# A change to a kernel

A Trainium2 kernel in Tile. Each change is traced through the code before it is run; then its result is given, and at the end why.

## The inputs

From the reference program:

~~~python
D_MODEL = 1024
BATCH = 1
SEQ = 256
DEPTH = 2
D_MIX = D_MODEL
SB_WIDTH = D_MIX // 2
CONV_WIDTH = D_MIX - SB_WIDTH
SB_HEAD_DIM = 64
SB_HEADS = SB_WIDTH // SB_HEAD_DIM
CONV_K = 3
Q_BLOCK = 128
D_FF = 7 * D_MODEL // 2
N_EXPERTS = 8
TOP_K = 2
D_PLE = 256
N_DENSE = (DEPTH + 1) // 2
N_MOE = DEPTH // 2
D_IN_PROJ = 3 * SB_WIDTH + 3 * CONV_WIDTH
EPS = 1e-6
kernel_name = "hybrid_stickbreak_shortconv_moe_ple"
_drawn_inputs = setup_inputs
def setup_inputs(seed: int = 0) -> dict:
    key = jax.random.key(seed)
    ks = jax.random.split(key, 24)
    def nrm(k, shape, scale):
        return jax.random.normal(k, shape, jnp.float32) * scale
    def gain(k, shape):
        return 1.0 + 0.02 * jax.random.normal(k, shape, jnp.float32)
    return {
        "x": nrm(ks[0], (BATCH, SEQ, D_MODEL), 1.0),
        "p": nrm(ks[1], (DEPTH, BATCH, SEQ, D_PLE), 1.0),
        "mix_norm_g": gain(ks[2], (DEPTH, D_MODEL)),
        "w_in": nrm(ks[3], (DEPTH, D_MODEL, D_IN_PROJ), D_MODEL ** -0.5),
        "q_norm_g": gain(ks[4], (DEPTH, SB_HEAD_DIM)),
        "k_norm_g": gain(ks[5], (DEPTH, SB_HEAD_DIM)),
        "conv_w": nrm(ks[6], (DEPTH, CONV_K, CONV_WIDTH), CONV_K ** -0.5),
        "conv_b": nrm(ks[7], (DEPTH, CONV_WIDTH), 0.02),
        "attn_out_g": gain(ks[8], (DEPTH, SB_WIDTH)),
        "conv_out_g": gain(ks[9], (DEPTH, CONV_WIDTH)),
        "w_o": nrm(ks[10], (DEPTH, D_MIX, D_MODEL), D_MIX ** -0.5),
        "ffn_norm_g": gain(ks[11], (DEPTH, D_MODEL)),
        "dense_w1": nrm(ks[12], (N_DENSE, D_MODEL, D_FF), D_MODEL ** -0.5),
        "dense_w3": nrm(ks[13], (N_DENSE, D_MODEL, D_FF), D_MODEL ** -0.5),
        "dense_w2": nrm(ks[14], (N_DENSE, D_FF, D_MODEL), D_FF ** -0.5),
        "router_w": nrm(ks[15], (N_MOE, D_MODEL, N_EXPERTS), D_MODEL ** -0.5),
        "moe_w1": nrm(ks[16], (N_MOE, N_EXPERTS, D_MODEL, D_FF), D_MODEL ** -0.5),
        "moe_w3": nrm(ks[17], (N_MOE, N_EXPERTS, D_MODEL, D_FF), D_MODEL ** -0.5),
        "moe_w2": nrm(ks[18], (N_MOE, N_EXPERTS, D_FF, D_MODEL), D_FF ** -0.5),
        "ple_norm_g": gain(ks[19], (DEPTH, D_MODEL)),
        "ple_gate_w": nrm(ks[20], (DEPTH, D_MODEL, D_MODEL), D_MODEL ** -0.5),
        "ple_proj_w": nrm(ks[21], (DEPTH, D_PLE, D_MODEL), D_PLE ** -0.5),
    }
def setup_inputs(seed=0):
    import zlib
    import numpy as np
    out = dict(_drawn_inputs(seed))
    spreads = {}
    factors = {'q_norm_g': 3.925,
     'k_norm_g': 7.594,
     'attn_out_g': 2.98,
     'conv_out_g': 2.71,
     'ple_norm_g': 29.512,
     'ffn_norm_g': 3.111}
    for name, (base, spread) in spreads.items():
        noise = np.random.default_rng([zlib.crc32(name.encode()), seed]).standard_normal(out[name].shape)
        drawn = base * np.exp(spread * noise) if base else spread * noise
        out[name] = __import__('jax').numpy.asarray(drawn.astype(out[name].dtype))
    for name, factor in factors.items():
        out[name] = (out[name] * factor).astype(out[name].dtype)
    return out
~~~

## The kernel

This version passes the check below. Parts that the changes do not touch are left out, as marked.

~~~python
from contextlib import ExitStack
import concourse.bass as bass
import concourse.tile as tile
from concourse import mybir
from concourse._compat import with_exitstack
F32 = mybir.dt.float32
BF16 = mybir.dt.bfloat16
F32R = mybir.dt.float32r
I32 = mybir.dt.int32
AF = mybir.ActivationFunctionType
ALU = mybir.AluOpType
AX = mybir.AxisListType
PSUM = bass.MemoryType.PSUM
P = 128
D = 1024
S = 256
NT = S // P
KD = D // P
NE = 8
NH = 8
DH = 64
NB = 7
PART = 1024
NPART = 5
LOADS = 13
EMB = 2
SPB = 2
EPS = 1e-6
G_MIX, G_FFN, G_PLE = 0, 16, 32
G_ATT, G_CONV = 48, 56
C_W, C_B = 64, 88
G_Q, G_K = 96, 98
ROUTER = 100
NPAR = 164
C_ID, C_LT, C_IOTA, C_E = 0, 128, 256, 384
NCONST = 448
@with_exitstack
def trunk(ctx: ExitStack, tc: tile.TileContext, a, out):
    nc = tc.nc
    pool = lambda name, bufs=1, **k: ctx.enter_context(tc.tile_pool(name=name, bufs=bufs, **k))
    const = pool("const")
    state = pool("state")
    rawp = pool("rawp", 14)
    wp = pool("wp", NPART)
    xp = pool("xp", 1)
    small = pool("small", 2)
    junkp = pool("junkp", 1)
    acc = pool("acc", 4, space=PSUM)
    mm = pool("mm", 2, space=PSUM)
    tp = pool("tp", 2, space=PSUM)
    tc.keep_in_program_order(nc.scalar.preload_act_table_set("natural_log_exp_and_others"))
    par = const.tile([P, NPAR], F32, name="par")
    nc.sync.dma_start(par, a["par"])
    cst = const.tile([P, NCONST], F32, name="cst")
# ... lines 55 to 58 left out
    mhalf = const.tile([P, 8], F32, name="mhalf")
    nc.vector.memset(mhalf, -0.5)
    gtr = const.tile([P, P], F32R, name="gtr")
    onesr = const.tile([P, P], F32R, name="onesr")
    one1 = const.tile([P, 1], F32, name="one1")
    nc.vector.memset(one1, 1.0)
    gqk = const.tile([P, 2], F32, name="gqk")
    nc.vector.scalar_tensor_tensor(gqk, par[:, G_Q:G_Q + 2], 0.125, par[:, G_K:G_K + 2],
                                   op0=ALU.mult, op1=ALU.mult)
    h = [state.tile([P, D], F32, name=f"h{t}") for t in range(NT)]
    def load(src, w=2048, n=1):
        raw = rawp.tile([P, w], F32, tag="raw", name="raw")
        for i in range(n):
            cs = slice(i * w // n, (i + 1) * w // n)
            nc.sync.dma_start(raw[:, cs], src[:, cs])
        return raw
    def split(raw, w=PART, pieces=1, eng=nc.vector):
        wh = wp.tile([P, w], F32R, tag="wh", name="wh")
        wl = wp.tile([P, w], F32R, tag="wl", name="wl")
        n = w // pieces
        for i in range(pieces):
            cs = slice(i * n, (i + 1) * n)
            nc.scalar.copy(wh[:, cs], raw[:, cs])
            eng.tensor_sub(wl[:, cs], raw[:, cs], wh[:, cs].bitcast(F32))
        return wh, wl
    def emb(l):
        return [(a["pT"][l].rearrange("p k s -> p (k s)"), S), (a["w_p"][l], D)]
    plan = []
    for l in range(2):
# ... lines 88 to 98 left out
    for i, x in enumerate(plan):
        if isinstance(x, list):
            flat += x[:4] + late
            late = x[4:]
            if i + 1 == len(plan) or not isinstance(plan[i + 1], list):
                flat += late
                late = []
        else:
            flat.append(x)
    plan = flat
    parts = [(x, c) for x in plan for c in range(-(-x[0].shape[-1] // PART))]
    ready = []
    raws = {}
    used = [0]
    pieces = [2]
    ahead = [NPART]
    def loads(upto):
        for i in range(len(ready), min(upto, len(parts))):
            (src, n), c = parts[i]
            if i not in raws:
                w = src.shape[-1]
                raw = load(src, w, 2 if i < 4 else 1)
                for j in range(-(-w // PART)):
                    raws[i + j] = raw[:, j * PART:min(w, (j + 1) * PART)]
    def prepare(upto, eng=nc.vector):
        loads(upto)
        while len(ready) < min(upto, len(parts)):
            i = len(ready)
            n = parts[i][0][1]
            raw = raws.pop(i)
            ready.append([x.rearrange("p (k n) -> p k n", n=n) for x in split(raw, raw.shape[-1], pieces[0], eng)])
    def weights(src=None, n=None, once=False, keep=0):
        if src is not None:
            width = src.shape[-1]
            raw = load(src, width)
            pw = min(width, PART)
            p = [[x.rearrange("p (k n) -> p k n", n=n) for x in split(raw[:, c:c + pw], pw)]
                 for c in range(0, width, pw)]
        else:
            (src, n), _ = parts[used[0]]
            i0, m = used[0], -(-src.shape[-1] // PART)
            used[0] += m
# ... lines 141 to 145 left out
        def at(k):
            c = k // kp
            if once and c not in seen:
                seen.add(c)
                if c:
                    prepare(i0 + c + ahead[0])
            return [x[:, k % kp, :] for x in p[c]]
        return at
    def mm3(ps, lh, ll, rh, rl, start, stop):
        nc.tensor.matmul(ps, ll, rh, start=start, stop=False)
        nc.tensor.matmul(ps, lh, rl, start=False, stop=False)
        nc.tensor.matmul(ps, lh, rh, start=False, stop=stop)
    def rstd(dst, ss, n):
        ms = small.tile(list(ss.shape), F32, tag="ms", name="ms")
        nc.vector.tensor_scalar(ms, ss, 1.0 / n, EPS, op0=ALU.mult, op1=ALU.add)
        nc.gpsimd.tensor_tensor(dst, ms, mhalf[:, 0:ss.shape[-1]], op=ALU.pow)
    class TokenRstd:
        def __init__(self, src=None):
            self.src = src or h
            self.ss = small.tile([P, 2, NT], F32, tag="ss", name="ss")
            self.r = None
        def part(self, n):
            for t in range(NT):
                junk = junkp.tile([P, 512], BF16, tag="junk", name="junk")
                nc.scalar.activation(junk, self.src[t][:, n * 512:(n + 1) * 512], AF.Square,
                                     accum_out=self.ss[:, n, t:t + 1])
        def done(self):
            nc.vector.tensor_add(self.ss[:, 0, :], self.ss[:, 0, :], self.ss[:, 1, :])
            self.r = small.tile([P, NT], F32, tag="r", name="r")
            rstd(self.r, self.ss[:, 0, :], D)
    def scaled_split(dh, dl, src, g):
        nc.scalar.activation(dh, src, AF.Identity, scale=g)
        nc.vector.scalar_tensor_tensor(dl, src, g, dh.bitcast(F32), op0=ALU.mult, op1=ALU.subtract)
    def x_tiles(raw=False):
        return [rawp.tile([P, KD, S], F32R, tag="raw", name=n) if raw else xp.tile([P, KD, S], F32R, tag=n, name=n)
                for n in ("xh", "xl")]
    class Transposed:
        def __init__(self, g0, other=(mm, "mm"), raw=False, src=None):
            self.g0, self.other, self.src = g0, other, src or h
            self.h, self.l = x_tiles(raw)
            self.rs = TokenRstd(self.src)
        def step(self, k):
            pts = []
            for kk, (pl, tag) in enumerate(((tp, "t"), self.other)):
                pts.append(pl.tile([P, 512], F32, tag=tag, name="pt"))
                for t in range(NT):
                    nc.tensor.transpose(pts[kk][:, t * P:(t + 1) * P],
                                        self.src[t][:, (k + kk) * P:(k + kk + 1) * P], ident)
            for kk in range(2):
                scaled_split(self.h[:, k + kk, :], self.l[:, k + kk, :], pts[kk][:, 0:S],
                             par[:, self.g0 + k + kk:self.g0 + k + kk + 1])
        def rest(self):
            self.step(4)
            self.step(6)
            if ahead[0] < NPART:
                ahead[0] = NPART
                prepare(used[0] - 2 + NPART)
            self.rs.part(0)
            self.rs.part(1)
            self.rs.done()
    def run(chunks, between=()):
        between = dict(between)
        for i, c in enumerate(chunks):
            c()
            for f in between.get(i, ()):
                f()
    def gemm_tokens(xh, xl, k0s, pss, done, srcs=None, first=False, final=False):
        chunks = []
        held = {}
        def chunk(i, t, ks=range(4)):
            if t == 0 and 0 in ks:
                held[i] = weights(*((srcs[i], 512) if srcs is not None else ()))
            if i == 0 and t == 0 and 0 in ks:
                held["ps"] = pss()
            ts = slice(t * P, (t + 1) * P)
            for k in ks:
                kk = k0s[i] + k
                mm3(held["ps"][t], xh[:, kk, ts], xl[:, kk, ts], *held[i](k),
                    start=(i == 0 and k == 0), stop=(i == len(k0s) - 1 and k == 3))
            if i == len(k0s) - 1 and 3 in ks:
                done(t, held["ps"][t])
        def halves(i, t):
            if i == 0:
                held["c"] = [held["ps"][t], *pss(1)]
            for c in range(2):
                cs = slice(c * S, (c + 1) * S)
                ps = held["c"][c][:, 0:S]
                for k in range(4):
                    kk = k0s[i] + k
                    mm3(ps, xh[:, kk, t * P:(t + 1) * P], xl[:, kk, t * P:(t + 1) * P], *[x[:, cs] for x in held[i](k)],
                        start=(i == 0 and k == 0), stop=(i == len(k0s) - 1 and k == 3))
                if i == len(k0s) - 1:
                    done(t, [ps, ps], (c,))
        def both(i):
            for k in range(4):
                for t in range(NT):
                    chunk(i, t, (k,))
        for i in range(len(k0s)):
            if i == 0 and first:
                chunks += [lambda: both(0), lambda: None]
                continue
            for t in range(NT):
                f = halves if final and t == NT - 1 else chunk
                chunks.append(lambda i=i, t=t, f=f: f(i, t))
        return chunks
    def banks(name, pl=acc, tag="acc"):
        return lambda n=NT: [pl.tile([P, 512], F32, tag=tag, name=name) for _ in range(n)]
    def mixer(l, xt, after):
        with tc.tile_pool(name="att", bufs=2) as ap, tc.tile_pool(name="att1", bufs=1) as a1:
            if l == 0:
                xh, xl = x_tiles()
                rs = TokenRstd()
                xsq = rawp.tile([P, KD, S], F32, tag="raw", name="xsq")
                raw = rawp.tile([P, 4, 512], F32, tag="raw", name="raw")
                xr = rawp.tile([P, KD, S], F32, tag="raw", name="xr")
                ready.extend([wp.tile([P, 2, 512], F32R, tag=n, name=n) for n in ("wh", "wl")] for _ in range(2))
# ... lines 262 to 266 left out
                for k in range(KD):
                    scaled_split(xh[:, k, :], xl[:, k, :], xr[:, k, :], par[:, G_MIX + k:G_MIX + k + 1])
                    if k < 4:
                        wh, wl = [x[:, k % 2, :] for x in ready[k // 2]]
                        nc.scalar.copy(wh, raw[:, k, :])
                        nc.vector.tensor_sub(wl, raw[:, k, :], wh.bitcast(F32))
                    nc.gpsimd.tensor_mul(xsq[:, k, :], xr[:, k, :], xr[:, k, :])
# ... lines 274 to 278 left out
            qk = rawp.tile([P, 2, 4, S], F32, tag="raw", name="qk")
            qT, kT = qk[:, 0], qk[:, 1]
            vg = {}
            def v_g():
                if not vg:
                    t = rawp.tile([P, 2, 1024], F32, tag="raw", name="vg")
                    vg["v"] = t[:, 0].rearrange("p (t d) -> p t d", t=NT)
                    vg["g"] = t[:, 1].rearrange("p (c s) -> p c s", c=4)
                return vg["v"], vg["g"]
            qn = rawp.tile([P, 2 * NT, 512], F32, tag="raw", name="qn")
            def tokens_in():
                pq = tp.tile([P, 512], F32, tag="t", name="pq")
                for t in range(NT):
                    nc.tensor.matmul(pq[:, t:t + 1], xsq[:, 0, t * P:(t + 1) * P], one1, start=True, stop=True)
                rs.r = small.tile([P, NT], F32, tag="r", name="r")
                rstd(rs.r, pq[:, 0:NT], D)
                nc.sync.dma_start(cst, a["cst"])
            def consts():
                gt = rawp.tile([P, P], F32, tag="raw", name="gt")
                nc.sync.dma_start(gt, a["gt"])
                nc.gpsimd.tensor_copy(gtr, gt)
                nc.gpsimd.tensor_copy(onesr, one1.broadcast_to([P, P]))
            def load_h():
                for t in range(NT):
                    nc.sync.dma_start(h[t], a["x"][t])
            def qkv_done(j):
                def done(t, ps):
# ... lines 306 to 311 left out
                    s8 = small.tile([P, NH], F32, tag="s8", name="s8")
                    nc.vector.reduce_sum(s8, n.rearrange("p (a d) -> p a d", d=DH), axis=AX.X)
                    r8 = small.tile([P, NH], F32, tag="r8", name="r8")
# ... lines 315 to 320 left out
            def head_T(j, t):
                def go():
                    pt = tp.tile([P, 512], F32, tag="t", name="pt")
                    n = qn[:, j * NT + t, :]
                    for c in range(4):
                        nc.tensor.transpose(pt[:, c * P:(c + 1) * P], n[:, c * P:(c + 1) * P], ident)
                    pv = pt.rearrange("p (c q) -> p c q", q=P)
                    if j == 0:
                        nc.vector.tensor_copy(qT[:, :, t * P:(t + 1) * P], pv)
                    else:
                        nc.scalar.activation(kT[:, :, t * P:(t + 1) * P], pv, AF.Identity, scale=gqk[:, l:l + 1])
                return go
            rbc = a1.tile([P, S], F32, tag="rbc", name="rbc")
            r2bc = a1.tile([P, S], F32, tag="r2bc", name="r2bc")
            def spread():
                rb = a1.tile([P, NT, P], F32, tag="bs", name="rb")
                prb = tp.tile([P, 512], F32, tag="t", name="prb")
                for t in range(NT):
                    nc.vector.tensor_scalar(rb[:, t, :], onesr.bitcast(F32), rs.r[:, t:t + 1], None, op0=ALU.mult)
                    nc.tensor.matmul(prb[:, t * P:(t + 1) * P], rb[:, t, :], ident, start=True, stop=True)
                nc.scalar.copy(rbc, prb[:, 0:S])
                nc.scalar.activation(r2bc, prb[:, 0:S], AF.Square)
            mh, ml = x_tiles(True)
            sqs = [a1.tile([P, S], F32, tag=f"sqs{i}", name="sqs") for i in range(2)]
            def mixed(i, k, src):
                gcol = (G_ATT, G_CONV)[i] + l * 4 + k
                scaled_split(mh[:, i * 4 + k, :], ml[:, i * 4 + k, :], src, par[:, gcol:gcol + 1])
                if k == 0:
                    nc.scalar.activation(sqs[i], src, AF.Square)
                else:
                    sq = ap.tile([P, S], F32, tag="sqk", name="sqk", bufs=1)
                    nc.scalar.activation(sq, src, AF.Square)
                    nc.gpsimd.tensor_add(sqs[i], sqs[i], sq)
            mask = lt.rearrange("p (o q) -> p o q", o=1).broadcast_to([P, 2, P])
            hd = {}
            def scores(i):
                hp, hs = i // 2, slice(i % 2 * DH, (i % 2 + 1) * DH)
                z = acc.tile([P, 512], F32, tag="acc", name="z")
                nc.tensor.matmul(z[:, 0:S], kT[hs, hp, 0:P], qT[hs, hp, :], start=True, stop=True)
                nc.tensor.matmul(z[:, S:S + P], kT[hs, hp, P:S], qT[hs, hp, P:S], start=True, stop=True)
                zz = z[:, 0:384]
                tt = ap.tile([P, 384], F32, tag="tt", name="tt", bufs=6)
# ... lines 363 to 365 left out
                sp = ap.tile([P, 3, P], F32, tag="sp", name="sp", bufs=SPB)
# ... lines 367 to 369 left out
                sph = ap.tile([P, 3, P], F32R, tag="sph", name="sph")
                nc.scalar.copy(sph, sp)
                spl = ap.tile([P, 3, P], F32R, tag="spl", name="spl")
                nc.gpsimd.tensor_sub(spl, sp, sph.bitcast(F32))
                nc.vector.scalar_tensor_tensor(tt, zz, 0.0, tt, op0=ALU.min, op1=ALU.subtract)
                hd[i] = (sph, spl, tt)
            def weigh(i):
                sph, spl, lb = hd[i]
                later = acc.tile([P, 512], F32, tag="acc", name="later")
                for n, x in enumerate((spl, sph)):
                    nc.tensor.matmul(later[:, 0:384], gtr, x.rearrange("p c q -> p (c q)"),
                                     start=(n == 0), stop=False)
                for n, x in enumerate((spl, sph)):
                    nc.tensor.matmul(later[:, P:S], onesr, x[:, 2, :], start=False, stop=(n == 1))
                nc.vector.tensor_sub(lb, lb, later[:, 0:384])
                nc.scalar.activation(lb, lb, AF.Exp)
# ... lines 386 to 388 left out
            def values(i):
                hp, hs = i // 2, slice(i % 2 * DH, (i % 2 + 1) * DH)
                w = hd.pop(i)
                v = vg["v"]
                if i % 2 == 0:
                    hd["po"] = tp.tile([P, 512], F32, tag="t", name="po")
                po = hd["po"]
                hc = slice(i * DH, (i + 1) * DH)
                nc.tensor.matmul(po[hs, 0:S], v[:, 0, hc], w.rearrange("p c q -> p (c q)")[:, 0:S],
                                 start=True, stop=False)
                nc.tensor.matmul(po[hs, P:S], v[:, 1, hc], w[:, 2, :], start=False, stop=True)
                if i % 2 == 1:
                    mixed(0, hp, po[:, 0:S])
            held = {}
            def conv_chunk(j, c):
                if c % 2 == 0:
                    held["w"] = weights()
                ps = mm.tile([P, 512], F32, tag="mm", name="pu")
                ms = slice(c % 2 * P, (c % 2 + 1) * P)
                for k in range(KD):
                    wh, wl = held["w"](k)
# ... lines 410 to 416 left out
                else:
                    bs = a1.tile([P, S], F32, tag="bs", name="bs")
                    nc.vector.tensor_mul(bs, ps[:, 0:S], rbc)
                    cv = ap.tile([P, S], F32, tag="cv", name="cv")
# ... lines 421 to 432 left out
            for j in range(3):
                cs = gemm_tokens(xh, xl, (0, 4), banks("pj"), qkv_done(j), first=(l == 0 and j == 0))
                chunks += cs
            for j in range(3):
                for c in range(4):
# ... lines 438 to 459 left out
            def part_rstd(i):
                pss_ = tp.tile([P, 512], F32, tag="t", name="pss")
                for t in range(NT):
                    nc.tensor.matmul(pss_[:, t:t + 1], sqs[i][:, t * P:(t + 1) * P], one1,
                                     start=True, stop=True)
                rm[i] = small.tile([P, NT], F32, tag=f"rm{i}", name="rm")
                rstd(rm[i], pss_[:, 0:NT], 512)
                while wait:
                    wait.pop(0)()
            def out_done(i, n):
                def done(t, ps):
                    def add():
                        hn = h[t][:, n * 512:(n + 1) * 512]
                        nc.vector.scalar_tensor_tensor(hn, ps, rm[i][:, t:t + 1], hn, op0=ALU.mult, op1=ALU.add)
                    if rm[i] is None:
                        wait.append(add)
                    else:
                        add()
                return done
            part = lambda i, n: gemm_tokens(mh, ml, (i * 4,), banks("po"), out_done(i, n))
            (c0, c1), (c2, c3), (c4, c5), (c6, c7) = part(0, 0), part(0, 1), part(1, 0), part(1, 1)
            c0(); c1()
            part_rstd(0)
# ... lines 483 to 489 left out
            c7()
            return nxt
    def hidden_T(m, fp):
        pt = tp.tile([P, 512], F32, tag="t", name="pt")
        for c in range(4):
            nc.tensor.transpose(pt[:, c * P:(c + 1) * P], m[:, c * P:(c + 1) * P], ident)
        th = fp.tile([P, 4, P], F32R, tag="th", name="th")
        tl = fp.tile([P, 4, P], F32R, tag="tl", name="tl")
        pv = pt.rearrange("p (c q) -> p c q", q=P)
        nc.scalar.copy(th, pv)
        nc.vector.tensor_sub(tl, pv, th.bitcast(F32))
        return th, tl
    def dense(l, xt, fill, nxt):
        with tc.tile_pool(name="ffn", bufs=4) as fp:
            xh, xl = xt.h, xt.l
            accs = [[None] * 2 for _ in range(NT)]
            def down_part(b, hf, hts, w, n, t):
                if accs[t][n] is None:
                    accs[t][n] = acc.tile([P, 512], F32, tag="acc", name="y")
                th, tl = hts[t]
                for c in range(2):
                    mm3(accs[t][n], th[:, hf * 2 + c, :], tl[:, hf * 2 + c, :],
                        *[x[:, n * 512:(n + 1) * 512] for x in w(c)],
                        start=(b == 0 and hf == 0 and c == 0),
                        stop=(b == NB - 1 and hf == 1 and c == 1))
            def down(b, hf, hts):
                w = weights()
                for n in range(2):
                    for t in range(NT):
                        down_part(b, hf, hts, w, n, t)
            prev = None
            for b in range(NB):
                ss = {}
                ms = {}
                def gate_done(t, ps):
                    ss[t] = fp.tile([P, 512], F32, tag="s", name="s", bufs=2)
                    nc.scalar.activation(ss[t], ps, AF.Silu, scale=xt.rs.r[:, t:t + 1])
                def up_done(t, ps):
                    ms[t] = fp.tile([P, 512], F32, tag="m", name="m", bufs=2)
                    nc.vector.scalar_tensor_tensor(ms[t], ps, xt.rs.r[:, t:t + 1], ss[t],
                                                   op0=ALU.mult, op1=ALU.mult)
# ... lines 531 to 542 left out
                hts = [hidden_T(ms[0], fp)]
                down(b - 1, 1, prev)
                if b == NB - 1:
                    fill[0]()
                hts.append(hidden_T(ms[1], fp))
                prev = hts
            for f in fill[1:]:
                f()
            w = [weights(), weights()]
            x = None
            for n in range(2):
                for t in range(NT):
                    for hf in range(2):
                        down_part(NB - 1, hf, prev, w[hf], n, t)
                    if n == 1:
                        if x is None:
                            x = nxt()
                        x.step(t * 2)
                for t in range(NT):
                    hn = h[t][:, n * 512:(n + 1) * 512]
                    nc.vector.tensor_add(hn, hn, accs[t][n])
            return x
    class Parts:
        def __init__(self):
            self.hh = rawp.tile([P, NT, D], F32R, tag="raw", name="hh")
            self.hl = rawp.tile([P, NT, D], F32R, tag="raw", name="hl")
        def part(self, n, t):
            cs = slice(n * 512, (n + 1) * 512)
            nc.scalar.copy(self.hh[:, t, cs], h[t][:, cs])
            nc.vector.tensor_sub(self.hl[:, t, cs], h[t][:, cs], self.hh[:, t, cs].bitcast(F32))
    class Route:
        def __init__(self, l):
            self.l = l
            self.rs = TokenRstd()
            self.split = Parts()
            self.hT = xp.tile([P, KD, S], F32, tag="xh", name="hT")
            self.lg = [mm.tile([P, 512], F32, tag="mm", name="plg") for _ in range(NT)]
            self.rg = const.tile([P, KD, NE], F32, tag="rg", name="rg")
            nc.vector.tensor_mul(self.rg, par[:, ROUTER:ROUTER + 64].rearrange("p (k e) -> p k e", e=NE),
                                 par[:, G_FFN + l * 8:G_FFN + l * 8 + 8]
                                 .rearrange("p (k o) -> p k o", o=1).broadcast_to([P, KD, NE]))
            self.bits = const.tile([P, 2, P], BF16, tag="bits", name="bits")
            nc.vector.tensor_copy(self.bits[:, 0, :], lt)
            nc.vector.tensor_copy(self.bits[:, 1, :], onesr.bitcast(F32))
        def half(self, n, t):
            pt = tp.tile([P, 4, P], F32, tag="t", name="pt")
            for k in range(4):
                nc.tensor.transpose(pt[:, k, :], h[t][:, (n * 4 + k) * P:(n * 4 + k + 1) * P], ident)
            ts = slice(t * P, (t + 1) * P)
            if t == 0:
                nc.scalar.copy(self.hT[:, n * 4:n * 4 + 4, ts], pt)
            else:
                nc.vector.tensor_copy(self.hT[:, n * 4:n * 4 + 4, ts], pt)
        def step(self, k):
            self.half(0, k // 2)
        def logits(self, n, t):
            for k in range(n * 4, n * 4 + 4):
                nc.tensor.matmul(self.lg[t][:, 0:NE], self.hT[:, k, t * P:(t + 1) * P], self.rg[:, k, :],
                                 start=(k == 0), stop=(k == KD - 1))
        def choose(self, mp, rp):
            self.mp, self.rp = mp, rp
            sh4 = [P, NT, NE, NE]
            lg = rp.tile([P, NT, NE], F32, tag="lg", name="lg")
            nc.scalar.copy(lg[:, 0, :], self.lg[0][:, 0:NE])
            nc.vector.tensor_copy(lg[:, 1, :], self.lg[1][:, 0:NE])
            own = lg.rearrange("p t (e o) -> p t e o", o=1).broadcast_to(sh4)
            oth = lg.rearrange("p t (o f) -> p t o f", o=1).broadcast_to(sh4)
            big = rp.tile(sh4, F32, tag="big", name="big")
            eq = rp.tile(sh4, F32, tag="eq", name="eq")
            nc.vector.tensor_tensor(eq, oth, own, op=ALU.is_equal)
            nc.vector.tensor_tensor(big, oth, own, op=ALU.is_gt)
            eqf = eq.rearrange("p t e f -> p t (e f)")
            nc.vector.tensor_mul(eqf, eqf, cst[:, C_E:C_E + 64].rearrange("p (o x) -> p o x", o=1)
                                 .broadcast_to([P, NT, 64]))
            nc.vector.tensor_add(big, big, eq)
            rank = rp.tile([P, NT, NE], F32, tag="rank", name="rank")
            nc.vector.reduce_sum(rank, big, axis=AX.X)
            sel = mp.tile([P, NT, NE], F32, tag="sel", name="sel")
            selb = rp.tile([P, NT, NE], BF16, tag="selb", name="selb")
            nc.vector.tensor_single_scalar(selb, rank, 1.5, op=ALU.is_lt)
            nc.vector.tensor_single_scalar(sel, rank, 1.5, op=ALU.is_lt)
            pp = tp.tile([P, 512], F32, tag="t", name="ppos")
            ltb, oneb = self.bits[:, 0, :], self.bits[:, 1, :]
            nc.tensor.matmul(pp[:, 0:8], ltb, selb[:, 0, :], start=True, stop=True)
            nc.tensor.matmul(pp[:, 8:16], ltb, selb[:, 1, :], start=True, stop=False)
            nc.tensor.matmul(pp[:, 8:16], oneb, selb[:, 0, :], start=False, stop=True)
            nc.tensor.matmul(pp[:, 16:24], oneb, selb[:, 0, :], start=True, stop=False)
            nc.tensor.matmul(pp[:, 16:24], oneb, selb[:, 1, :], start=False, stop=True)
            pos = mp.tile([P, NT, NE], F32, tag="pos", name="pos")
            nc.vector.tensor_copy(pos.rearrange("p t e -> p (t e)"), pp[:, 0:16])
            self.sel, self.pos, self.lgs, self.cnts = sel, pos, lg, pp
        def counts(self):
            cmax = self.rp.tile([P, 1], F32, tag="cmax", name="cmax")
            nc.vector.reduce_max(cmax, self.cnts[:, 16:24], axis=AX.X)
            self.cnt = self.mp.tile([P, 1], I32, tag="cnt", name="cnt")
            nc.vector.tensor_copy(self.cnt, cmax)
        def gates(self):
            mp, rp, r, lg = self.mp, self.rp, self.rs.r, self.lgs
            bc = lambda c: c.rearrange("p (t o) -> p t o", o=1).broadcast_to([P, NT, NE])
            self.r = mp.tile([P, NT], F32, tag="rk", name="rk")
            nc.vector.tensor_copy(self.r, r)
            nc.vector.tensor_mul(lg, lg, bc(r))
            top = rp.tile([P, NT], F32, tag="top", name="top")
            nc.vector.reduce_max(top, lg, axis=AX.X)
            gate = mp.tile([P, NT, NE], F32, tag="gate", name="gate")
            nc.vector.tensor_sub(gate, lg, bc(top))
            nc.scalar.activation(gate, gate, AF.Exp)
            nc.vector.tensor_mul(gate, gate, self.sel)
            den = rp.tile([P, NT], F32, tag="den", name="den")
            nc.vector.reduce_sum(den, gate, axis=AX.X)
            nc.vector.reciprocal(den, den)
            nc.vector.tensor_mul(gate, gate, bc(den))
            self.gate = gate
    class Gather:
        def __init__(self, rt, pos, es, mp, parts, raw):
            self.rt, self.n, self.mp, self.parts = rt, len(es), mp, parts
            self.sl = mp.tile([P, NT, self.n, P], F32R, tag="sl", name="sl")
            for t in range(NT):
                for i, e in enumerate(es):
                    nc.vector.tensor_scalar(self.sl[:, t, i, :], iota, pos[:, t, e], rt.sel[:, t, e],
                                            op0=ALU.is_equal, op1=ALU.mult)
            self.h, self.l = x_tiles(raw)
        def step(self, k, pl=tp, tag="t", apart=False):
            w = self.n * P
            pts = []
            for kk in range(2):
                if apart or not pts:
                    pt = pl.tile([P, 512], F32, tag=tag, name="pg")
                pts.append(pt[:, 0:w] if apart else pt[:, kk * S:kk * S + w])
                i = 0
                for t in range(NT):
                    for src in (self.parts.hl, self.parts.hh):
                        nc.tensor.matmul(pts[kk], src[:, t, (k + kk) * P:(k + kk + 1) * P],
                                         self.sl[:, t, :, :].rearrange("p i s -> p (i s)"),
                                         start=(i == 0), stop=(i == 2 * NT - 1))
                        i += 1
            for kk in range(2):
                gc = G_FFN + self.rt.l * 8 + k + kk
                scaled_split(self.h[:, k + kk, 0:w], self.l[:, k + kk, 0:w], pts[kk],
                             par[:, gc:gc + 1])
        def slots(self, i):
            pt = tp.tile([P, 512], F32, tag="t", name="psl")
            sl = [self.sl[:, t, i, :].bitcast(F32) for t in range(NT)]
            for t in range(NT):
                nc.tensor.transpose(pt[:, t * P:(t + 1) * P], sl[t], ident)
            for t in range(NT):
                nc.tensor.matmul(pt[:, S:S + 1], sl[t], self.rt.r[:, t:t + 1], start=(t == 0), stop=(t == NT - 1))
            slT = self.mp.tile([P, S], F32R, tag="slT", name="slT")
            rk = self.mp.tile([P, 1], F32, tag="rslot", name="rslot")
            nc.scalar.copy(rk, pt[:, S:S + 1])
            nc.scalar.copy(slT, pt[:, 0:S])
            return slT, rk
    def expert_up(ws, b, g, i, rk, fp):
        ts = slice(i * P, (i + 1) * P)
        st = {}
        def chunk(j, hf):
            if hf == 0:
                st[j] = mm.tile([P, 512], F32, tag="mm", name="pe")
            w = weights(ws[j](b, hf), 512) if ws else weights(once=True)
            for k in range(4):
                kk = hf * 4 + k
                mm3(st[j], g.h[:, kk, ts], g.l[:, kk, ts], *w(k),
                    start=(kk == 0), stop=(kk == KD - 1))
            if hf == 1:
                if j == 0:
                    st["s"] = fp.tile([P, 512], F32, tag="s", name="s")
                    nc.scalar.activation(st["s"], st[0], AF.Silu, scale=rk())
                else:
                    st["m"] = fp.tile([P, 512], F32, tag="m", name="m")
                    nc.vector.scalar_tensor_tensor(st["m"], st[1], rk(), st["s"], op0=ALU.mult, op1=ALU.mult)
        return [lambda j=j, hf=hf: chunk(j, hf) for j in range(2) for hf in range(2)], st
    def expert_down(w2, b, ht, ys):
        st = []
        def chunk(hf):
            if hf == 0:
                st.extend(ht())
            if b == 0 and hf == 0:
                ys.extend(acc.tile([P, 512], F32, tag="acc", name="y") for _ in range(2))
            th, tl = st
            w = weights(w2(b, hf), D) if w2 else weights(once=True)
            for c in range(2):
                for n in range(2):
                    mm3(ys[n], th[:, hf * 2 + c, :], tl[:, hf * 2 + c, :],
                        *[x[:, n * 512:(n + 1) * 512] for x in w(c)],
                        start=(b == 0 and hf == 0 and c == 0), stop=(b == NB - 1 and hf == 1 and c == 1))
        return [lambda: chunk(0), lambda: chunk(1)]
    def y_split(ys, y, n):
        if not y:
            t = rawp.tile([P, 2, D], F32R, tag="raw", name="y")
            y.extend((t[:, 0], t[:, 1]))
        ns = slice(n * 512, (n + 1) * 512)
        nc.scalar.copy(y[0][:, ns], ys[n])
        nc.vector.tensor_sub(y[1][:, ns], ys[n], y[0][:, ns].bitcast(F32))
    def combine(hin, hout, y, slT, gcol, n, pl=tp, tag="t", late=None):
        ns = slice(n * 512, (n + 1) * 512)
        for t in range(NT):
            pc = pl.tile([P, 512], F32, tag=tag, name="pc")
            nc.tensor.matmul(pc, slT[:, t * P:(t + 1) * P], y[1][:, ns], start=True, stop=False)
            nc.tensor.matmul(pc, slT[:, t * P:(t + 1) * P], y[0][:, ns], start=False, stop=True)
            add = (lambda t=t, pc=pc: nc.vector.scalar_tensor_tensor(
                hout[t][:, ns], pc, gcol(t), hin[t][:, ns], op0=ALU.mult, op1=ALU.add))
            if late is None:
                add()
            else:
                late.append(add)
    class Moe:
        def __init__(self, rt, m1, mp):
            self.rt, self.m1, self.mp, self.out = rt, m1, mp, None
        def pair(self, p, parts):
            return Gather(self.rt, self.rt.pos, [slice(e, e + 1) for e in (2 * p, 2 * p + 1)], self.mp,
                          parts, p % 2 == 1)
        def route(self):
            mp, rt = self.mp, self.rt
            n = len(ready)
            rt.logits(0, 0)
            rt.logits(0, 1)
            rt.rs.part(0)
            prepare(n + 1)
            rt.half(1, 0)
            rt.half(1, 1)
            rt.logits(1, 0)
            rt.logits(1, 1)
            rt.split.part(1, 0)
            rt.split.part(1, 1)
            rt.choose(self.m1, self.m1)
            g = self.pair(0, rt.split)
            rt.counts()
            rt.rs.part(1)
            rt.rs.done()
            prepare(n + 2)
            for i, k in enumerate(range(0, KD, 2)):
                g.step(k, *((acc, "acc") if i % 2 else (tp, "t")), apart=True)
            rt.gates()
            return g
        def main(self, first, fill):
            mp, rt = self.mp, self.rt
            col = lambda e: slice(e, e + 1)
            g = {0: first}
            sT = {}
            ys = {e: [] for e in range(NE)}
            yp = {e: [] for e in range(NE)}
            ht = None
            split = None
            def back(e, n, **where):
                if self.out is None:
                    t = rawp.tile([P, NT, D], F32, tag="raw", name="hout")
                    self.out = [t[:, 0], t[:, 1]]
                combine(self.out if e else h, self.out, yp[e], sT[e][0], lambda t: rt.gate[:, t, col(e)], n, **where)
            for e in range(NE):
                for b in range(NB):
                    up, st = expert_up(None, b, g[e // 2], e % 2, lambda: sT[e][1], mp)
                    pe_, pb = (e, b - 1) if b else (e - 1, NB - 1)
                    dn = expert_down(None, pb, lambda: ht, ys[pe_]) if pe_ >= 0 else ()
                    up[0]()
                    more = e % 2 == 1 and e < NE - 1
                    if more and b == 2:
                        split = Parts()
                        split.part(0, 0)
                        split.part(0, 1)
                    if (e, b) == (0, 1):
                        ht = hidden_T(ht, mp)
                    if b == 0:
                        sT[e] = g[e // 2].slots(e % 2)
                    up[1]()
                    if b == 1 and e:
                        back(e - 1, 0)
                    up[2]()
                    if b == 1 and e:
                        back(e - 1, 1)
                    up[3]()
                    if more:
                        if b == 2:
                            split.part(1, 0)
                            split.part(1, 1)
                            g[e // 2 + 1] = self.pair(e // 2 + 1, split)
                        if 3 <= b < 7:
                            g[e // 2 + 1].step((b - 3) * 2)
                    if dn:
                        dn[0]()
                    ht = hidden_T(st["m"], mp) if dn else st["m"]
                    if dn:
                        dn[1]()
                        if (e, b) == (NE - 1, EMB):
                            for f in fill:
                                f()
                        if pb == NB - 1:
                            y_split(ys[pe_], yp[pe_], 0)
                            y_split(ys[pe_], yp[pe_], 1)
            e = NE - 1
            ahead[0] = 1
            def down(w, hf, n):
                for c in range(2):
                    mm3(ys[e][n], ht[0][:, hf * 2 + c, :], ht[1][:, hf * 2 + c, :],
                        *[x[:, n * 512:(n + 1) * 512] for x in w(c)], start=False, stop=(hf == 1 and c == 1))
            w = weights()
            down(w, 0, 0)
            down(w, 0, 1)
            w = weights()
            prepare(used[0] + 1)
# ... lines 842 to 847 left out
            back(e, 1, pl=acc, tag="acc", late=late)
            return late
        def over(self):
            rt, mp = self.rt, self.mp
            pos2 = self.m1.tile([P, NT, NE], F32, tag="pos2", name="pos2")
            nc.vector.tensor_single_scalar(pos2, rt.pos, float(-P), op=ALU.add)
            split = Parts()
            for n in range(2):
                for t in range(NT):
                    split.part(n, t)
            with tc.For_i(0, NE, 1) as e:
                ce = bass.ds(e, 1)
                g = Gather(rt, pos2, [ce], mp, split, False)
                for k in range(0, KD, 2):
                    g.step(k)
# ... lines 863 to 873 left out
    def embedding(srcs=None):
        st = {}
        def go(t, n):
            if not st:
                st["pp"] = rawp.tile([P, NT, D], F32, tag="raw", name="pp")
                st["p"], st["w"] = [weights(*x) for x in srcs] if srcs else (weights(), weights(keep=1))
            ts = slice(t * P, (t + 1) * P)
            ns = slice(n * 512, (n + 1) * 512)
            ps = mm.tile([P, 512], F32, tag="mm", name="ppp")
            for k in range(2):
                mm3(ps, *[x[:, ts] for x in st["p"](k)], *[x[:, ns] for x in st["w"](k)],
                    start=(k == 0), stop=(k == 1))
            nc.scalar.copy(st["pp"][:, t, ns], ps)
        return [lambda t=t, n=n: go(t, n) for t in range(NT) for n in range(2)], lambda: st["pp"]
    def gated_embedding(l, pp, xt, p2, nxt=None, src=None):
        def done(n):
            def f(t, ps, part=range(2)):
                for c in part:
                    cs = slice(n * 512 + c * S, n * 512 + (c + 1) * S)
                    sg = p2.tile([P, S], F32, tag="sm"[c], name="sg")
                    src_ = ps[c] if isinstance(ps, list) else ps[:, c * S:(c + 1) * S]
                    nc.scalar.activation(sg, src_, AF.Sigmoid, scale=xt.rs.r[:, t:t + 1])
                    nc.vector.tensor_mul(sg, sg, pp()[:, t, cs])
                    if l == 0:
                        nc.vector.tensor_add(h[t][:, cs], h[t][:, cs], sg)
                    else:
                        nc.vector.tensor_add(sg, sg, xt.src[t][:, cs])
                        nc.sync.dma_start(out[t][:, cs], sg)
            return f
        c = []
        for n in range(2):
            c += gemm_tokens(xt.h, xt.l, (0, 4), banks("pgate"), done(n),
                             None if src is None else [src[n, 0], src[n, 1]], final=(l == 1 and n == 1))
        between = {0: [xt.rest]}
        res = {}
        if nxt is not None:
            def make():
                res["x"] = nxt()
                res["x"].step(0)
            between[6] = [make, lambda: res["x"].step(2)]
        run(c, between)
        return res.get("x")
    with tc.manual_schedule(engines={mybir.EngineType.PE}):
        ffn = mixer(0, None, lambda: Transposed(G_FFN, (acc, "acc")))
        prep, pp = embedding()
        xt = dense(0, ffn, prep, lambda: Transposed(G_PLE, raw=True))
        with tc.tile_pool(name="ple2", bufs=2) as p2:
            mix = gated_embedding(0, pp, xt, p2, lambda: Transposed(G_MIX + 8))
        rt = mixer(1, mix, lambda: Route(1))
        rt.split.part(0, 0)
        rt.split.part(0, 1)
        with tc.tile_pool(name="moe1", bufs=1) as m1, tc.tile_pool(name="moe2", bufs=2) as mp:
            prep, pp = embedding()
            moe = Moe(rt, m1, mp)
            pieces[0] = 1
            def last(pp, src=None, late=()):
                xt = Transposed(G_PLE + 8, src=moe.out)
                xt.step(0)
                xt.step(2)
                for f in late:
                    f()
                gated_embedding(1, pp, xt, mp, None, src)
            with tc.manual_schedule(engines={mybir.EngineType.Activation, mybir.EngineType.DVE}):
                loads(len(ready) + 2 * LOADS)
                late = moe.main(moe.route(), prep)
                ahead[0] = 3
# ... lines 940 to 946 left out
def _layout(inp):
# ... lines 948 to 950 left out
    def rows(w, kb, nb):
        lead = w.shape[:-2]
        k, n = w.shape[-2:]
        w = w.reshape(*lead, k // (kb * P), kb, P, n // nb, nb)
        i = len(lead)
        w = w.transpose(*range(i), i + 3, i, i + 2, i + 1, i + 4)
        return c(w.reshape(*lead, n // nb, k // (kb * P), P, kb * nb))
    def down(w):
        lead = w.shape[:-2]
        w = w.reshape(*lead, NB, 2, 2, P, D)
        i = len(lead)
        return c(w.transpose(*range(i), i, i + 1, i + 3, i + 2, i + 4).reshape(*lead, NB, 2, P, 2 * D))
    w_in = np.empty((2, 6, 2, P, 2048), np.float32)
    w_in[:, 0:3] = rows(f["w_in"][:, :, 0:1536], 4, 512)
# ... lines 965 to 983 left out
    cst[:, C_E:C_E + 64] = (e[None, :] < e[:, None]).reshape(1, 64)
    return {
        "x": c(f["x"].reshape(NT, P, D)),
        "xT": c(f["x"].reshape(S, KD, P).transpose(2, 1, 0)),
# ... lines 988 to 1002 left out
def kernel(**inputs):
# ... lines 1004 to 1008 left out
    aps = {n: nc.dram_tensor(n, v.shape, mybir.dt.from_np(v.dtype), kind="ExternalInput").ap()
           for n, v in arrays.items()}
    out = nc.dram_tensor("out", (NT, P, D), F32, kind="ExternalOutput").ap()
    with tile.TileContext(nc) as tc:
        trunk(tc, aps, out)
    r = run_bass_kernel_spmd(nc, [arrays], core_ids=[0])
    return r.results[0]["out"].reshape(1, S, D)
~~~

## The check

Each version is built for the chip and then run in the instruction-level simulator with its race detector on. The run must end, and the outputs must be finite and agree with the reference within bounds. A version can fail by a data race, a semaphore race, a deadlock, NaN or inf, wrong values, a read of memory that it has not written, or a refusal by the build. The simulator fills memory that was never written with NaN and refuses most reads of bytes that still belong to an earlier tile. Tile gives a tile its slot at its first write; tiles of one tag take their slots in the order in which the code first writes them, while other ready work may be reordered; a deadlock over slots is found when the kernel is built. The race detector takes semaphore waits and drains, with what follows from them, as order. Queue order serves between TensorE's matmuls and transposes, except in the row-tile case below; on another engine it does not order a compute instruction's write after an earlier compute instruction's read, whatever the distance. It also counts as data races, when nothing orders them, two engines on one PSUM bank and 32-partition quadrant, reads included; two matmuls from different row tiles of one tiling mode into one bank and quadrant; and two Pool instructions in which different Q7 cores both read or both write the same 16 partitions, the cores being counted from each operand's start partition. A wait on an engine's compute instruction covers its earlier compute instructions. Most reads of SBUF or PSUM bytes last written under another tensor's name are refused, padding included.

## Change 1, to the kernel above

~~~diff
--- before.py
+++ after.py
@@ -564,17 +564,25 @@
             return x
     class Parts:
         def __init__(self):
-            self.hh = rawp.tile([P, NT, D], F32R, tag="raw", name="hh")
-            self.hl = rawp.tile([P, NT, D], F32R, tag="raw", name="hl")
+            self.x = {}
+        def half(self, n):
+            if n not in self.x:
+                self.x[n] = rawp.tile([P, 2, NT, 512], F32R, tag="raw", name="hx")
         def part(self, n, t):
-            cs = slice(n * 512, (n + 1) * 512)
-            nc.scalar.copy(self.hh[:, t, cs], h[t][:, cs])
-            nc.vector.tensor_sub(self.hl[:, t, cs], h[t][:, cs], self.hh[:, t, cs].bitcast(F32))
+            self.half(n)
+            hh, hl = self.x[n][:, 0, t, :], self.x[n][:, 1, t, :]
+            hn = h[t][:, n * 512:(n + 1) * 512]
+            nc.scalar.copy(hh, hn)
+            nc.vector.tensor_sub(hl, hn, hh.bitcast(F32))
+        def block(self, k, t):
+            return [self.x[k // 4][:, i, t, k % 4 * P:(k % 4 + 1) * P] for i in (1, 0)]
     class Route:
         def __init__(self, l):
             self.l = l
             self.rs = TokenRstd()
             self.split = Parts()
+            self.split.half(0)
+            self.split.half(1)
             self.hT = xp.tile([P, KD, S], F32, tag="xh", name="hT")
             self.lg = [mm.tile([P, 512], F32, tag="mm", name="plg") for _ in range(NT)]
             self.rg = const.tile([P, KD, NE], F32, tag="rg", name="rg")
@@ -671,8 +679,8 @@
                 pts.append(pt[:, 0:w] if apart else pt[:, kk * S:kk * S + w])
                 i = 0
                 for t in range(NT):
-                    for src in (self.parts.hl, self.parts.hh):
-                        nc.tensor.matmul(pts[kk], src[:, t, (k + kk) * P:(k + kk + 1) * P],
+                    for src in self.parts.block(k + kk, t):
+                        nc.tensor.matmul(pts[kk], src,
                                          self.sl[:, t, :, :].rearrange("p i s -> p (i s)"),
                                          start=(i == 0), stop=(i == 2 * NT - 1))
                         i += 1
@@ -811,9 +819,10 @@
                         back(e - 1, 1)
                     up[3]()
                     if more:
-                        if b == 2:
+                        if b == 5:
                             split.part(1, 0)
                             split.part(1, 1)
+                        if b == 2:
                             g[e // 2 + 1] = self.pair(e // 2 + 1, split)
                         if 3 <= b < 7:
                             g[e // 2 + 1].step((b - 3) * 2)
~~~

### Trace

1. The diff, hunk by hunk.
- `Parts.__init__`, `half`, `part`, `block`: the tiles `hh` and `hl`, each `[P, NT, D]` F32R under tag "raw" of `rawp` (14 slots), become up to two tiles `hx` of `[P, 2, NT, 512]`, one per column half n, under the same tag. Index 0 of the second axis is the high part, index 1 the low part.
- `Route.__init__`: calls `half(0)` and `half(1)`, so both tile() calls come early.
- `Gather.step`: the stationary operands come from `block(k + kk, t)`. PSUM tiles and start/stop flags are untouched.
- `Moe.main`: `split.part(1, 0)` and `split.part(1, 1)` move from b == 2 to b == 5 for e = 1, 3, 5. `self.pair` stays at b == 2.

2. Slot size. `hx` holds 2 × 2 × 512 × 4 = 8192 bytes per partition. The old `hh` held 2 × 1024 × 4 = 8192, and `load` with w = 2048 also takes 8192. The tag's slot size is unchanged, so no space sum is needed.

3. Does `block` address the columns that the old slice did? Old: `src[:, t, (k + kk) * P:(k + kk + 1) * P]`. New: `self.x[k // 4][:, i, t, k % 4 * P:(k % 4 + 1) * P]`; Python reads `k % 4 * P` as `(k % 4) * P`.
- Block 0: x[0], columns 0:128, written from `h[t][:, 0:512]`, so model columns 0:128.
- Block 3: x[0], 384:512.
- Block 4: x[1], 0:128, written from `h[t][:, 512:1024]`, so model columns 512:640.
- Block 7: x[1], 384:512, model columns 896:1024.
`for i in (1, 0)` gives low then high, as `(hl, hh)` did. The group is still four matmuls, `start=(i == 0)`, `stop=(i == 2 * NT - 1)`. The comprehension's `i` is local to `block` and leaves the counter in `step` alone. Each operand is a contiguous `[128, 128]` F32R view in SBUF, legal as a stationary operand.

4. Writers in `part`. `nc.scalar.copy(hh, hn)` writes 512 columns at element offset t × 512; `nc.vector.tensor_sub(hl, hn, hh.bitcast(F32))` writes at 1024 + t × 512. Both SBUF inputs of the subtraction start at partition 0, the same quadrant. The high and low parts now share one tile written by two engines, at disjoint bytes; the read of `hh` by VectorE after the ScalarE write is a tracked dependency for which Tile emits the wait. Four `part` calls cover both tiles fully.

5. First gather, `Moe.route`. `rt.split.part(0, 0)` and `(0, 1)` run after `mixer(1, ...)`; `rt.split.part(1, 0)` and `(1, 1)` run before `g.step(k, ...)` for k = 0, 2, 4, 6. All blocks are written under `hx` before they are read. The early `half` calls take no slot, because a slot is given at the first write. x[0] is first written where `hh` was; x[1] is first written in `route`, later than `hl` was, but before `loads(len(ready) + 2 * LOADS)` no longer: that call is traced ahead of `moe.route()`. This needs its own step.

6. Can those loads take the slot that x[1] needs? `loads` covers 26 parts counted from `len(ready)`. A 2048-wide source gives two parts per raw tile, so up to 13 raw tiles (LOADS = 13). At that point the tag holds x[0] (live until gather step k = 2) plus 13 loads: 14 slots, the whole pool. In the passing version `hh` and `hl` were both live there, giving 15 against 14, so its last load waited for a release. That release comes from `prepare(n + 1)` onward, which splits one part per call and frees a raw tile when both its parts are split. Some of the 26 parts may already sit in `raws` or belong to narrower sources; the plan lines are left out.

7. Follow the new order. x[1] is written after all the loads in tag order, so `part(1, 0)` needs a free slot. Before it `route` traces only `prepare(n + 1)`, which splits part n. `prepare(n + 2)` is traced after `part(1, 0)`, and ScalarE and VectorE are now under `manual_schedule`, so its copy queues behind the `hx` write.
- Case A: part n is the second half of a raw tile already loaded. That tile is live at the start; parts n+1 to n+25 need 13 more tiles (the last reaches part n+26). Total demand: x[0] + 1 + 13 = 15. The split of part n frees one slot, which the 13th load takes, being earlier in tag order. x[1] then finds x[0] + 13 = 14 held. The next release needs `prepare(n + 2)` and a further split, both behind the blocked copy.
- Case B: part n is the first half of a tile. The 26 parts fill 13 tiles, x[0] makes 14, and `prepare(n + 1)` frees nothing, since part n+1 shares the tile. x[1] again has no slot.

8. Test the count against the passing code. In case B it has `hh`, `hl` and 12 loads resident, with the 13th load waiting on the sync queue. No ScalarE write into tag "raw" waits behind it until `x_tiles(raw)`, and `pair(0)` passes `p % 2 == 1`, False, so it uses `xp`. The gather finishes, `hh` and `hl` are released, and the load proceeds by then at the latest. The constant 13 is therefore compatible with over-subscription in the old order, which is harmless only because both tiles already had slots. In case A two loads wait, equally harmless. The agreement supports the count, and the new order removes exactly that protection. One escape exists: if the plan's narrower sources or sizes lowered the tile count to 12. The printed `emb` sources are 512 wide (one part, one tile) and 2048 wide, which can only raise the count per part. The lines that build `plan` and the middle of `weights` are left out.

9. Can x[0] be released first? It is read by `g.step(0)` and `g.step(2)`, whose matmuls need `self.sl` from VectorE, traced after `part(1, ·)`'s `tensor_sub` in a manually ordered queue. It cannot. The cycle: the `hx` copy waits for a slot, slots wait for splits and gather steps, and those queue behind the copy.

10. The moved writes in `main`. Steps run at b = 3, 4, 5, 6 with k = 0, 2, 4, 6. At b = 5 `split.part(1, ·)` is traced before `step(4)`, the first reader of x[1]. `back` writes `self.out`, not `h`, so the source is unchanged between b = 2 and b = 5. `Gather.__init__` at b = 2 only stores `parts`. This hunk closes. `over` writes all four parts before its loop.

11. Weighing. Indices, operands and the moved writes are sound. The one fault is slot order in tag "raw": x[1] is first written after thirteen prefetch loads that, with x[0], fill all 14 slots, and every release lies behind it on ordered queues. It depends on the tile count of the prefetch, partly set by unseen lines, but both printed cases lead to it. The forecast is a slot deadlock found when the kernel is built; a pass would need a smaller prefetch than the printed constants give.

Verdict before the run: it deadlocks (chance of passing: 30 in 100).

### Result

The version deadlocked.

~~~text
DeadlockException: Deadlock detected!
Tile hx_4700 (needed by I-4839, InstTensorCopy from kernel.py::575) is waiting for a slot of tag 'raw' of pool 'rawp' (bufs=14); all of that tag's slots are held by hx_4699, raw_4777, raw_4779, raw_4781, raw_4783, raw_4785, raw_4787, raw_4789, raw_4791, raw_4793, raw_4795, raw_4797, raw_4799, raw_4801.
If the tiles on a line above must be live at the same time, raise bufs= for their tag or give some of them another tag.
  line 1021, in kernel: with tile.TileContext(nc) as tc:
~~~

## Trying a fix

Step 7 found this: hx_4700 is x[1], hx_4699 is x[0], and raw_4777 to raw_4801 are thirteen prefetch tiles, filling `bufs=14`. A repair must leave x[1] one slot; trimming only the prefetch call by one two-part tile does so without moving the split.

~~~diff
--- before.py
+++ after.py
@@ -944,5 +944,5 @@
                 gated_embedding(1, pp, xt, mp, None, src)
             with tc.manual_schedule(engines={mybir.EngineType.Activation, mybir.EngineType.DVE}):
-                loads(len(ready) + 2 * LOADS)
+                loads(len(ready) + 2 * (LOADS - 1))
                 late = moe.main(moe.route(), prep)
                 ahead[0] = 3
~~~

Twelve prefetch tiles plus x[0] and x[1] make 14 slots. A half-used older tile would be released by `prepare(n + 1)` before x[1] is written. The dropped source is loaded later through `prepare`. In `main`, x[1] at b == 5 adds to no more live tiles than the old `hh` and `hl` did. The remaining risk is a further slot wait tied to left-out lines of `weights` or to the later load order; it looks small. Chance of passing: 84 in 100.

The patched version passed the check.

The run confirms that giving back one slot at the prefetch call is enough for the check; the patched version was not run on a chip. The patch cures the fault: `self.x[1]` gets a slot before anything that waits on it, and the split and the later writes at b == 5 stay. It gives up one source of early prefetch, whose load is now traced later.

## Why change 1 failed

Tile gives a slot at a tile's first write, in code order within the tag, so `self.split.half(1)` reserves nothing and the prefetch loads come before `self.x[1]`. A release that needs work traced behind a waiting write on the same engine, held in order by `manual_schedule`, cannot serve it. The rule is Tile's slot order.

In the passing kernel `hh` and `hl` both got slots at `rt.split.part(0, 0)`, before the loads, so the excess only delayed a DMA.

On a chip. The build stops while the instructions are being ordered, so no program exists and nothing reaches a chip.

The trace in hindsight. Steps 6, 7 and 9 decided it. The holders fit both cases of step 7, and the message does not tell them apart. Step 8 is false in "No ScalarE write into tag "raw" waits behind it until `x_tiles(raw)`": `y_split` at e = 1, b == 0 writes the tag on ScalarE earlier, and so does `Parts` through `part` at e = 1, b == 2. The conclusion stands, as both follow the first gather. The tile count in steps 6 to 8 rested partly on the left-out `plan` and `weights` lines; the message settles it and closes the escape of 12. Step 10 named no second fault, and the patched version, which keeps the moved writes, showed none.

To carry over. When a change splits a tile so that one piece is first written later, count the live tiles of its tag at that first write, prefetch loads included, against bufs. Then check whether any release that could serve it is traced ahead of that write on engines held in program order.
